# A change to a kernel

A Trainium2 kernel in raw Bass. Each change is traced through the code before it is run; then its result is given, and at the end why.

## The inputs

From the reference program:

~~~python
D_MODEL = 2048
BATCH = 1
SEQ = 256
DEPTH = 1
EPS = 1e-6
D_MIX = D_MODEL
RET_HEADS = 8
RET_DV = D_MIX // (2 * RET_HEADS)
RET_DK = RET_DV // 2
RET_CHUNK = 128
RET_W = RET_HEADS * RET_DV
NSA_HEADS = 8
NSA_GROUPS = 2
NSA_HPG = NSA_HEADS // NSA_GROUPS
NSA_DH = D_MIX // (2 * NSA_HEADS)
NSA_W = NSA_HEADS * NSA_DH
KV_W = NSA_GROUPS * NSA_DH
CMP_LEN = 32
CMP_STRIDE = 16
CMP_HIDDEN = 2 * NSA_DH
SEL_BLOCK = 64
SEL_TOPK = 16
SEL_QCHUNK = 32
WINDOW = 512
WIN_QBLOCK = 128
N_BUCKETS = 32
MAX_DISTANCE = 128
PEER_HEADS = 8
PEER_NKEYS = 128
PEER_N = PEER_NKEYS * PEER_NKEYS
PEER_DQ = 256
PEER_TOPK = 16
PEER_TOKCHUNK = 128
SPLITS = (RET_HEADS * RET_DK, RET_HEADS * RET_DK, RET_W, RET_W, NSA_W, 6 * KV_W, 3 * NSA_HEADS)
IN_COLS = 2 * RET_HEADS * RET_DK + 2 * RET_W + NSA_W + 6 * KV_W + 3 * NSA_HEADS
kernel_name = 'hybrid_retnet_nsa_peer'
_drawn_inputs = setup_inputs
def setup_inputs(seed: int = 0) -> dict:
    key = jax.random.key(seed)
    ks = jax.random.split(key, 16)
    nrm = jax.random.normal
    f32 = jnp.float32
    return {
        'x': nrm(ks[0], (BATCH, SEQ, D_MODEL), f32),
        'norm1_g': 1.0 + 0.02 * nrm(ks[1], (DEPTH, D_MODEL), f32),
        'w_in': nrm(ks[2], (DEPTH, D_MODEL, IN_COLS), f32) * D_MODEL ** -0.5,
        'rel_bias': 0.5 * nrm(ks[3], (N_BUCKETS, NSA_HEADS), f32),
        'ret_gn_g': 1.0 + 0.02 * nrm(ks[4], (DEPTH, RET_W), f32),
        'cmp_pe': 0.2 * nrm(ks[5], (DEPTH, 2, CMP_LEN, NSA_DH), f32),
        'cmp_w1': nrm(ks[6], (DEPTH, 2, CMP_LEN * NSA_DH, CMP_HIDDEN), f32) * (CMP_LEN * NSA_DH) ** -0.5,
        'cmp_w2': nrm(ks[7], (DEPTH, 2, CMP_HIDDEN, NSA_DH), f32) * CMP_HIDDEN ** -0.5,
        'nsa_out_g': 1.0 + 0.02 * nrm(ks[8], (DEPTH, NSA_W), f32),
        'w_out': nrm(ks[9], (DEPTH, D_MIX, D_MODEL), f32) * D_MIX ** -0.5,
        'norm2_g': 1.0 + 0.02 * nrm(ks[10], (DEPTH, D_MODEL), f32),
        'peer_wq': nrm(ks[11], (DEPTH, D_MODEL, PEER_HEADS * PEER_DQ), f32) * D_MODEL ** -0.5,
        'peer_subkeys': nrm(ks[12], (DEPTH, 2, PEER_NKEYS, PEER_DQ // 2), f32) * (PEER_DQ // 2) ** -0.5,
        'peer_u': nrm(ks[13], (DEPTH, PEER_N, D_MODEL), f32) * D_MODEL ** -0.5,
        'peer_v': 0.5 * nrm(ks[14], (DEPTH, PEER_N, D_MODEL), f32),
        'norm_f_g': 1.0 + 0.02 * nrm(ks[15], (D_MODEL,), f32),
    }
def setup_inputs(seed=0):
    import zlib
    import numpy as np
    out = dict(_drawn_inputs(seed))
    spreads = {}
    factors = {}
    for name, (base, spread) in spreads.items():
        noise = np.random.default_rng([zlib.crc32(name.encode()), seed]).standard_normal(out[name].shape)
        drawn = base * np.exp(spread * noise) if base else spread * noise
        out[name] = __import__('jax').numpy.asarray(drawn.astype(out[name].dtype))
    for name, factor in factors.items():
        out[name] = (out[name] * factor).astype(out[name].dtype)
    return out
~~~

## The kernel

This version passes the check below. Parts that the changes do not touch are left out, as marked.

~~~python
import math
from contextlib import ExitStack
import concourse.bass as bass
import numpy as np
from concourse import mybir
F32 = mybir.dt.float32
F32R = mybir.dt.float32r
U32 = mybir.dt.uint32
ALU = mybir.AluOpType
ACT = mybir.ActivationFunctionType
AX = mybir.AxisListType
P = 128
T = 256
D = 2048
KT = D // P
EPS = 1e-6
RET_HEADS, RET_DK = 8, 64
# ... lines 18 to 22 left out
N_BUCKETS, MAX_DISTANCE = 32, 128
# ... lines 24 to 29 left out
RAW = 4
PAIRS = 8
M_OUT1, M_OUT2, M_WQ, M_PEER = 44, 52, 60, 76
HALF = NKEYS // 2
# ... lines 34 to 36 left out
SPLIT_0 = m_v(0)
SPREAD_AT = 24
REST_COLS = 192
TD = 192
# ... lines 41 to 43 left out
GROUP = 4
ROUTED = 32
GATE_BLOCKS, BATCHES = HALF - ROUTED, TD // 8
GATED_EARLY = ROUTED
# ... lines 48 to 88 left out
WINDOWS_W = (PER_GROUP - 1) * CMP_STRIDE + P
def window_at(w): return 256 - CMP_STRIDE * (w - 8) - (CMP_LEN - 1)
def last_window(g): return min(PER_GROUP * g + PER_GROUP, WINDOWS) - 1
def constants():
# ... lines 93 to 97 left out
    half = RET_DK // 2
# ... lines 99 to 119 left out
    for g in range(4):
        part = far[0:N_BUCKETS, window_at(last_window(g)):][:, 0:WINDOWS_W]
        windows[N_BUCKETS * g:N_BUCKETS * (g + 1), 0:part.shape[1]] = part
    return base, mid, decay, onehots, windows
MID_W = 3 * NSA_HEADS + 2 * T + NSA_HEADS + 2 * CPAD
def build(nc, a, out):
    with ExitStack() as ctx:
        def sb(name, shape, dt=F32):
            return ctx.enter_context(nc.sbuf_tensor(name, shape, dt))
        def sem(name):
            return ctx.enter_context(nc.semaphore(name))
        bank = [ctx.enter_context(nc.psum_tensor(f"bank{b}", [P, 512], F32)) for b in range(8)]
        def at(name, words, shape, dt=F32):
            return nc.alloc_sbuf_tensor_at(name, shape, dt, offset=SBUF_0 + 4 * words)
        raw = at("raw", 0, [P, RAW, D])
        hi = at("hi", 8192, [P, 2, D], F32R)
        lo = at("lo", 12288, [P, 2, D], F32R)
# ... lines 137 to 145 left out
        xr = at("xr", 22528, [P, KT, 2 * TD], F32R)
        gs = at("gs", 45056, [P, 2, 2048])
        wm = at("wm", 49152, [P, 2, 2 * TD], F32R)
# ... lines 149 to 159 left out
        xn_last = at("xn_last", 52712, [P, 2, TD])
# ... lines 161 to 230 left out
        hidden = arena[:, 0:HALF * TD]
        rows_dram = nc.dram_tensor("bias_rows", (NSA_HEADS, P, BIAS_W), F32, kind="Internal").ap()
        res_dram = nc.dram_tensor("residual", (P, 4096), F32, kind="Internal").ap()
        gate_dram = nc.dram_tensor("gate_matrix", (STORED_GROUPS, P, TD, GROUP_J), F32, kind="Internal").ap()
        raw_loaded = [sem(f"raw_loaded{s}") for s in range(RAW)]
        hi_ready, lo_ready, block_done, cmp_done, acc_evacuated = (
            sem(s) for s in ("hi_ready", "lo_ready", "block_done", "cmp_done", "acc_evacuated"))
        x_loaded = [sem(f"x_loaded{x}") for x in range(4)]
        bias_in_loaded, windows_loaded, gains_loaded, base_loaded, wg_loaded, mid_loaded, decay_loaded, xres_loaded = (
            sem(s) for s in ("bias_in_loaded", "windows_loaded", "gains_loaded", "base_loaded", "wg_loaded", "mid_loaded", "decay_loaded", "xres_loaded"))
        consts_ready, act_hi_ready, act_lo_ready, sq_ready, ss_ready, log_ready, rstd_ready, xn_ready, sq_summed, sq_step, unscaled = (
            sem(s) for s in ("consts_ready", "act_hi_ready", "act_lo_ready", "sq_ready", "ss_ready", "log_ready", "rstd_ready", "xn_ready",
                             "sq_summed", "sq_step", "unscaled"))
        rows_ready, rows_copied, rows_stored, bias_loaded, cbias_ready, cbias_copied = (
            sem(s) for s in ("rows_ready", "rows_copied", "rows_stored", "bias_loaded", "cbias_ready", "cbias_copied"))
        wg_hi_ready, wg_lo_ready, gate_acc, gate_scaled, gate_turned, gate_exp, gate_step, gate_ready = (
            sem(s) for s in ("wg_hi_ready", "wg_lo_ready", "gate_acc", "gate_scaled", "gate_turned", "gate_exp", "gate_step", "gate_ready"))
        blk_ready, parts_copied, hid_turned, hid_ready, kc_acc, kc_copied, zeroed, wide_ready, vc_acc, vch_ready, v_turned, v_copied = (
            sem(s) for s in ("blk_ready", "parts_copied", "hid_turned", "hid_ready", "kc_acc", "kc_copied", "zeroed", "wide_ready", "vc_acc", "vch_ready",
                             "v_turned", "v_copied"))
        cs_acc, cstep, cexp, pc_ready, pcT_acc, pcT_copied = (
            sem(s) for s in ("cs_acc", "cstep", "cexp", "pc_ready", "pcT_acc", "pcT_copied"))
        s_acc, s_biased, s_max, s_nmax, p_exp, p_rec, p_coef, p_ready, pT_acc, pT_copied, pv_done, o_copied = (
            sem(s) for s in ("s_acc", "s_biased", "s_max", "s_nmax", "p_exp", "p_rec", "p_coef", "p_ready", "pT_acc",
                             "pT_copied", "pv_done", "o_copied"))
        halves_swapped, rot_sin, rot_cos, rotated, rv_turned, rv_copied, rv_summed, rv_centred = (
            sem(s) for s in ("halves_swapped", "rot_sin", "rot_cos", "rotated", "rv_turned", "rv_copied", "rv_summed", "rv_centred"))
        osq_ready, oss_acc, olog, orstd, mixed = (sem(s) for s in ("osq_ready", "oss_acc", "olog", "orstd", "mixed"))
        r_acc, r_decayed, y_acc, y_copied, ysq_ready, yss_acc, ylog, yrstd, silu_ready, ynorm = (
            sem(s) for s in ("r_acc", "r_decayed", "y_acc", "y_copied", "ysq_ready", "yss_acc", "ylog",
                             "yrstd", "silu_ready", "ynorm"))
        res_stored, q_scores, q_copied, route, route_exp, choices_ready, ch_turned, ch_copied = (
            sem(s) for s in ("res_stored", "q_scores", "q_copied", "route", "route_exp", "choices_ready", "ch_turned", "ch_copied"))
        exp_due, sparse_spread, acc_begun, xs_ready, picked_ready, pairs_loaded = (
            sem(s) for s in ("exp_due", "sparse_spread", "acc_begun", "xs_ready", "picked_ready", "pairs_loaded"))
# ... lines 266 to 274 stand in the diff
            sem(s) for s in ("onehots_ready", "gate_rows", "gate_evac", "res_loaded"))
        gate_stored = [sem(f"gate_stored{s}") for s in range(2)]
        gate_loaded = [sem(f"gate_loaded{s}") for s in range(2)]
        gated, wm_hi, wm_lo, half_kept, sums_done, fin_sq, fin_sum, fin_log, fin_rstd, fin_ready, gf_loaded, out_stored = (
            sem(s) for s in ("gated", "wm_hi", "wm_lo", "half_kept", "sums_done", "fin_sq", "fin_sum", "fin_log", "fin_rstd",
                             "fin_ready", "gf_loaded", "out_stored"))
# ... lines 281 to 287 left out
        def _(sp):
            def load(src, n):
                sp.dma_start(raw[:, n % RAW, :], src).then_inc(raw_loaded[n % RAW], 16)
            def load_after(src, m, s):
                sp.wait_ge(hi_ready, m + 1)
                sp.wait_ge(lo_ready, m + 1)
                sp.dma_start(raw[:, s, :], src).then_inc(raw_loaded[s], 16)
# ... lines 295 to 314 left out
            with sp.Fori(1, 4) as lap:
                for r in range(2):
                    load_after(a["w_in"][2 * lap + (PAIRS + r)], 2 * lap + (PAIRS - 2 + r), 2 * r)
                    sp.wait_ge(cmp_done, 2 * lap + (r - 1))
                    sp.dma_start(raw[:, 2 * r + 1, :], a["cmp_w1"][2 * lap + r]).then_inc(raw_loaded[2 * r + 1], 16)
            for s in range(RAW):
                if s % 2:
                    sp.wait_ge(cmp_done, 7 + s // 2)
                    sp.dma_start(raw[:, s, :], a["w_in"][16 + s]).then_inc(raw_loaded[s], 16)
                else:
                    load_after(a["w_in"][16 + s], 14 + s // 2, s)
            with sp.Fori(5, W_IN_TILES // RAW) as lap:
                for s in range(RAW):
                    load_after(a["w_in"][RAW * lap + s], RAW * lap + (s - RAW), s)
# ... lines 329 to 333 left out
            with sp.Fori(1, KT // RAW) as lap:
                for s in range(RAW):
                    load_after(a["w_out"][RAW * lap + s], RAW * lap + (M_OUT1 - RAW + s), s)
            with sp.Fori(0, KT // RAW) as lap:
                for s in range(RAW):
                    load_after(a["wq"][RAW * lap + s], RAW * lap + (M_WQ - RAW + s), s)
            def load_after_block(src, done, s):
                sp.wait_ge(block_done, done)
                sp.dma_start(raw[:, s, :], src).then_inc(raw_loaded[s], 16)
            def load_after_v(src, done, s):
                sp.wait_ge(v_lo_ready, done)
                sp.dma_start(raw[:, s, :], src).then_inc(raw_loaded[s], 16)
            for half in range(2):
# ... lines 347 to 353 stand in the diff
                    with sp.Fori(1, HALF // RAW) as lap:
                        for s in range(RAW):
                            load_after_block(a["u"][RAW * lap + s], RAW * lap + (m_u(0) - RAW + s + 1), s)
                def load_v(mv, s):
# ... lines 358 to 364 stand in the diff
                first = 0 if half == 0 else HALF // GROUP_J - GATED_EARLY // GROUP_J
                for q in range(early):
                    for r in range(GROUP_J):
                        load_v(GROUP_J * q + r, r % RAW)
                        if half == 0 and q == 0 and r == 3:
                            sp.wait_ge(gate_rows, BATCHES)
                            sp.wait_ge(res_stored, 16)
                            sp.dma_start(res_back[:, :], res_dram).then_inc(res_loaded, 16)
                    if q == 1:
                        for s in range(2):
                            sp.wait_ge(gate_stored[s], 16 * (TD // 32))
# ... lines 376 to 384 left out
            sp.wait_ge(block_done, m_v(1) + 8)
# ... lines 386 to 400 left out
        def _(pool):
# ... lines 402 to 404 left out
            pool.wait_ge(block_done, PAIRS)
            for part in range(2):
                first = P * (1 - part)
                skew = bass.AP(tensor=rows_dram.tensor, offset=P - 1 + first,
                               ap=[[BIAS_W - 1, P], [P * BIAS_W, NSA_HEADS], [1, P * (part + 1)]])
                pool.dma_start(bias[:, :, P * part:P * part + P * (part + 1)], skew).then_inc(bias_loaded, 16)
            pool.wait_ge(acc_evacuated, RK + 4)
# ... lines 412 to 415 left out
            pool.wait_ge(acc_evacuated, M_WQ)
            pool.dma_start(res_dram, res).then_inc(res_stored, 16)
            pool.wait_ge(picked_ready, 1)
            for part in range(2):
                pool.dma_start(pairs[TS * part:TS * (part + 1), :, :],
                               picked[TS:P, :, PAIR_TILES * part:PAIR_TILES * (part + 1)]).then_inc(pairs_loaded, 16)
# ... lines 422 to 436 left out
            for b in range(PAIRS_LISTED, 4 * HALF):
# ... lines 438 to 445 left out
                if ahead:
                    pool.wait_ge(block_done, M_PEER + b - 1 - GATHER_LEAD)
# ... lines 448 to 452 left out
        def _(pe):
# ... lines 454 to 458 left out
            def weights_block(m, s, others=0, act_count=0, grain=4, x=act, beside=None):
                pe.wait_ge(hi_ready, m + 1)
                pe.wait_ge(lo_ready, m + 1)
                if not (isinstance(m, int) and m < 2):
                    pe.wait_ge(acc_evacuated, m - (others + 1))
                for k in range(KT):
# ... lines 465 to 467 left out
                    w = slice(k * P, (k + 1) * P)
                    last = product(bank[s % 2][:, 0:T], hi[:, s % 2, w], lo[:, s % 2, w], x[:, k, 0:T], x[:, k, T:2 * T],
                                   k == 0, k == KT - 1)
                    if k == KT - 1:
                        last.then_inc(block_done, 1)
                    if beside:
                        beside(k)
            def w_out_block(m, s, k0, act_count=0):
                pe.wait_ge(hi_ready, m + 1)
                pe.wait_ge(lo_ready, m + 1)
                pe.wait_ge(acc_evacuated, m - 1)
                for f in range(2):
                    for k in range(8):
# ... lines 481 to 483 left out
                        w = slice((8 * f + k) * P, (8 * f + k + 1) * P)
                        last = product(bank[s % 2][:, f * T:(f + 1) * T], hi[:, s % 2, w], lo[:, s % 2, w],
                                       act[:, k0 + k, 0:T], act[:, k0 + k, T:2 * T], k == 0, k == 7)
                last.then_inc(block_done, 1)
            rows = N_BUCKETS + 1
            pe.wait_ge(windows_loaded, 32)
            for x in range(PER_GROUP):
                for g in range(4):
                    w = PER_GROUP * g + x
                    if w < WINDOWS:
                        z, part = window_at(w) - window_at(last_window(g)), slice(N_BUCKETS * g, N_BUCKETS * (g + 1))
                        last = mm(bank[3 + g][:, x * 8:x * 8 + 8], windows[part, z:z + P], rb_groups[part, :], start=True, stop=True)
# ... lines 496 to 509 left out
            for k in range(KT):
                mm(bank[7][0:48, T:2 * T], wg_r[:, k, 0:48], act[:, k, 0:T], start=(k == 0), stop=False, skip_group_check=True)
                last = mm(bank[7][0:24, T:2 * T], wg_r[:, k, 0:24], act[:, k, T:2 * T], start=False, stop=(k == KT - 1),
                          skip_group_check=True)
# ... lines 514 to 524 left out
            for j in range(8):
# ... lines 526 to 528 left out
                for l in range(8):
                    at, x = (CMP_LEN * kind + 8 * q + l) * 30, 32 * (l % 4)
                    last = mm(bank[7][x:x + 30, 2 * P * kind:2 * P * (kind + 1)], blk_flat[:, at:at + 30],
                              raw[:, slot, l * 2 * P:(l + 1) * 2 * P], start=(q == 0 and l < 4), stop=(q == 3 and l >= 4),
                              skip_group_check=True)
# ... lines 534 to 593 left out
            def r_scores(h):
                part = slice(RET_DK * (h % 2), RET_DK * (h % 2 + 1))
                q, k, dst = tile(RQ + h // 2)[part, :], tile(RK + h // 2)[part, :], bank[2 + h % 2]
# ... lines 597 to 672 left out
            weights_block(M_WQ, 0, act_count=KT + 6, grain=2, x=h_parts)
# ... lines 674 to 680 left out
            for s in range(1, RAW):
                weights_block(M_WQ + s, s, x=h_parts)
            with pe.Fori(1, KT // RAW) as lap:
                for s in range(RAW):
                    weights_block(RAW * lap + (M_WQ + s), s, x=h_parts)
            def u_block(r, s):
                pe.wait_ge(raw_loaded[s], (r - s) * (16 // RAW) + 16 * ((m_u(0) + 8) // RAW + 1))
                pe.wait_ge(acc_evacuated, r + (M_PEER - 1))
                for k in range(KT):
                    last = mm(bank[s % 2][:, 0:TD], raw[:, s, k * P:(k + 1) * P], xn[:, k, 0:TD], start=(k == 0), stop=(k == KT - 1))
                last.then_inc(block_done, 1)
            def u_split_block(r, s, opening=False):
                if opening:
                    pe.wait_ge(half_kept, r + 1)
                    pe.wait_ge(xr_lo, KT)
# ... lines 696 to 711 stand in the diff
                u_block(r, r)
                if r == 0:
                    pe.wait_ge(decay_loaded, 32)
                    pe.wait_ge(acc_evacuated, M_PEER)
                    for x in range(8):
                        tt, g0 = 1 - x // 4, 4 * (x % 4)
# ... lines 718 to 723 left out
                if r == 1:
                    pe.wait_ge(acc_begun, 4)
                    for c in range(4):
                        for j in range(4):
                            k = 4 * c + j
                            for part in range(2):
                                last = mm(bank[4 + c][TS * part:TS * (part + 1), j * P:(j + 1) * P], xn[:, k, TD:T], ident,
                                          start=True, stop=True)
                    last.then_inc(sparse_spread, 1)
                if r == 0:
                    pe.wait_ge(q_copied, 6)
                    for c in range(4):
                        if c == 2:
                            pe.wait_ge(q_copied, 8)
                        for j in range(4):
                            k = 4 * c + j
                            for part in range(2):
                                last = mm(bank[(4, 5, 2, 3)[c]][TS * part:TS * (part + 1), j * P:(j + 1) * P],
                                          res[:, k * T + TD:(k + 1) * T], ident, start=True, stop=True)
                        last.then_inc(sparse_spread, 1)
            with pe.Fori(1, ROUTED // RAW) as lap:
                for s in range(RAW):
                    u_block(RAW * lap + s, s)
# ... lines 747 to 764 left out
            for half in range(2):
                if half:
                    for r in range(RAW):
                        u_split_block(r, r, opening=(r < 2))
                    with pe.Fori(1, HALF // RAW) as lap:
                        for s in range(RAW):
                            u_split_block(RAW * lap + s, s)
                else:
                    pe.wait_ge(gate_evac, BATCHES)
                    pe.wait_ge(gate_applied, BATCHES)
                def v_block(mv, s, opening=False, closing=False):
                    pe.wait_ge(wm_hi, mv + (HALF * half + 1))
# ... lines 777 to 821 stand in the diff
                        if dc % 2 == 0:
                            pe.wait_ge(fold_even, dc // 2 + 1)
                            pe.wait_ge(fold_odd, dc // 2 + 1)
                        last = mm(bank[4 + dc // 2][TS * (dc % 2):TS * (dc % 2 + 1), :], fold_rows, fold_in[:, dc * 512:(dc + 1) * 512],
                                  start=True, stop=True)
                    last.then_inc(folded, 1)
                for s in range(RAW):
                    v_block(s, s, opening=(s == 0))
                if half == 0:
                    pe.wait_ge(res_loaded, 16)
                    for dc in range(4):
                        for j in range(4):
                            k = 4 * dc + j
                            mm(bank[dc][:, j * P:(j + 1) * P], res_back[:, k * T:k * T + P],
                               ident, start=False, stop=False, skip_group_check=True)
                    for dc in range(4):
                        for j in range(4):
                            k, x = 4 * dc + j, j % 2
                            last = mm(bank[4 + dc][TS * x:TS * (x + 1), j * P:(j + 1) * P], res_back[:, k * T + P:k * T + TD],
                                      ident, start=False, stop=False, skip_group_check=True)
                    last.then_inc(res_added, 1)
                with pe.Fori(1, HALF // RAW - 1) as lap:
                    for s in range(RAW):
                        v_block(RAW * lap + s, s)
                for s in range(RAW):
                    v_block(HALF - RAW + s, s, closing=(s == RAW - 1))
# ... lines 848 to 852 left out
        def _(ac):
            do = nc.scalar.activation
            def round_block(m, s, raw_slot, laps):
                ac.wait_ge(raw_loaded[raw_slot], 16 * laps)
                if not (isinstance(m, int) and m < 2):
                    ac.wait_ge(block_done, m - 1)
                do(hi[:, s % 2, :], raw[:, raw_slot, :], ACT.Copy).then_inc(hi_ready, 1)
# ... lines 860 to 862 left out
            def round_lap(m, lap, s, base_lap):
                ac.wait_ge(raw_loaded[s], 16 * lap + 16 * base_lap)
                ac.wait_ge(block_done, m - 1)
                do(hi[:, s % 2, :], raw[:, s, :], ACT.Copy).then_inc(hi_ready, 1)
# ... lines 867 to 879 left out
            for k in range(KT):
                if k % 4 == 0:
                    ac.wait_ge(x_loaded[k // 4], 16)
                do(act[:, k, 0:T], hT[:, k * T:(k + 1) * T], ACT.Copy, scale=g1[:, k:k + 1]).then_inc(act_hi_ready, 1)
            for m in range(1, PAIRS):
# ... lines 885 to 887 left out
                if m == 2:
# ... lines 889 to 891 left out
                    do(head_rows, bank[2][0:NSA_HEADS, 0:BIAS_W], ACT.Copy).then_inc(rows_copied, 1)
                    ac.wait_ge(wg_loaded, 16)
                    do(wg_r[:, :, 0:24], wg, ACT.Copy).then_inc(wg_hi_ready, 1)
# ... lines 895 to 902 left out
            with ac.Fori(0, 4) as lap:
                for r in range(2):
                    ac.wait_ge(raw_loaded[2 * r], 16 * lap + 16 * (PAIRS // RAW + 1))
                    ac.wait_ge(block_done, 2 * lap + (PAIRS + r - 1))
                    do(hi[:, r, :], raw[:, 2 * r, :], ACT.Copy).then_inc(hi_ready, 1)
# ... lines 908 to 911 left out
            for x in range(0, P, 32):
                do(hid_parts[x:x + 30, :], bank[7][x:x + 30, :], ACT.Copy).then_inc(parts_copied, 1)
# ... lines 914 to 917 left out
            do(kc[:, 0:30], bank[4][:, 0:30], ACT.Copy).then_inc(kc_copied, 1)
            ac.wait_ge(cbias_copied, 7)
            for tt in range(2):
                ac.wait_ge(v_turned, tt + 1)
                do(v_tok[:, tt, :], bank[2 + tt][:, :], ACT.Copy).then_inc(v_copied, 1)
# ... lines 923 to 930 left out
            def copy_pT(u):
# ... lines 932 to 934 left out
                do(ptw[:, u % 2, :], bank[4 + u % 2][:, 0:3 * P], ACT.Copy).then_inc(pT_copied, 1)
            def copy_o(h):
                ac.wait_ge(pv_done, 2 * h + 2)
                do(tile(NQ + h), bank[6 + h % 2][:, 0:T], ACT.Copy).then_inc(o_copied, 1)
            for m in range(UNIT0, M_OUT2):
                round_static(m)
                if m == M_OUT1:
                    ac.wait_ge(mixed, 8)
                    ac.wait_ge(block_done, W_IN_TILES)
                    for k in range(0, 8, 2):
                        do(act[:, 8 + k:10 + k, 0:T], tile(NQ + k, 2).rearrange("p (k t) -> p k t", k=2), ACT.Copy).then_inc(act_hi_ready, 1)
# ... lines 946 to 949 left out
                if m == UNIT0 + 1:
                    ac.wait_ge(pcT_acc, 1)
                    do(pcT, bank[7][:, 0:T], ACT.Copy).then_inc(pcT_copied, 1)
# ... lines 953 to 962 left out
                if m in (TURN_V + 1, TURN_V + 2):
                    ac.wait_ge(rot_sin, 4)
                    for half in range(2):
                        tt = m - TURN_V - 1
                        ac.wait_ge(rv_turned, 2 * tt + half + 1)
                        do(rv_tok[:, tt, half * 512:(half + 1) * 512], bank[4 + half][:, :], ACT.Copy).then_inc(rv_copied, 1)
# ... lines 969 to 976 left out
                if 0 <= i < 4:
                    for h in (2 * i, 2 * i + 1):
                        ac.wait_ge(y_acc, h + 1)
                        do(tile(RV + h), bank[4 + h % 2][:, 0:T], ACT.Copy).then_inc(y_copied, 1)
# ... lines 981 to 983 left out
                if i == 1:
                    ac.wait_ge(acc_evacuated, W_IN_TILES)
# ... lines 986 to 994 left out
                if i == 7:
                    ac.wait_ge(ynorm, 16)
                    do(act[:, 0:8, 0:T], tile(RV, 8).rearrange("p (k t) -> p k t", k=8), ACT.Copy).then_inc(act_hi_ready, 1)
            nc.scalar.preload_act_table_set("natural_log_exp_and_others")
            def round_h(c):
                for k in (2 * c, 2 * c + 1):
                    last = do(h_parts[:, k, 0:T], res[:, k * T:(k + 1) * T], ACT.Copy, scale=g2[:, k:k + 1])
# ... lines 1002 to 1004 left out
            for c in range(8):
                round_static(M_OUT2 + c)
                if c:
                    ac.wait_ge(acc_evacuated, M_OUT2 + c)
                    round_h(c - 1)
                    square_h(c - 1)
            round_static(M_WQ)
            ac.wait_ge(acc_evacuated, M_WQ)
            round_h(7)
            round_static(M_WQ + 1)
# ... lines 1015 to 1017 left out
            for s in range(2, RAW):
                round_static(M_WQ + s)
            with ac.Fori(1, KT // RAW) as lap:
                for s in range(RAW):
                    round_lap(RAW * lap + (M_WQ + s), lap, s, (M_WQ + 8) // RAW + 1)
            def hidden_block(r):
                ac.wait_ge(block_done, m_u(0) + r + 1)
                do(hidden[:, r * TD:(r + 1) * TD], bank[r % 2][:, 0:TD], ACT.Gelu_apprx_tanh).then_inc(acc_evacuated, 1)
            def hidden_gelu(r):
                ac.wait_ge(u_summed, r + 1)
                cols = hidden[:, r * TD:(r + 1) * TD]
                do(cols, cols, ACT.Gelu_apprx_tanh).then_inc(acc_evacuated, 1)
            def pair_gelus(b):
                for q in gelus_at(b):
                    ac.wait_ge(dots_ready, GROUP * (q + 1))
                    cols = hcol[:, GROUP * q:GROUP * (q + 1)]
                    do(cols, cols, ACT.Gelu_apprx_tanh).then_inc(hcol_ready, 1)
            for x in range(8):
                ac.wait_ge(q_scores, x + 1)
                do(sc[:, 1 - x // 4, 4 * (x % 4):4 * (x % 4) + 4, :].rearrange("p g k -> p (g k)"),
                   bank[2 + x % 6][:, :], ACT.Copy).then_inc(q_copied, 1)
            for c in range(4):
                ac.wait_ge(sparse_spread, c + 1)
                do(acc[:, c * 512:(c + 1) * 512], bank[(4, 5, 2, 3)[c]][:, :], ACT.Copy, scale=0.5).then_inc(acc_begun, 1)
            ac.wait_ge(res_stored, 16)
            hidden_block(0)
            ac.wait_ge(sparse_spread, 5)
            for c in range(4):
                do(xs[:, c * 512:(c + 1) * 512], bank[4 + c][:, :], ACT.Copy).then_inc(xs_ready, 1)
# ... lines 1047 to 1059 stand in the diff
                    ac.wait_ge(wm_lo, SPREAD_AT - 1)
                if k >= 5:
                    ac.wait_ge(xr_lo, min(k, math.ceil(1.5 * k - 6.5)))
                src = xn_last[:, k - KT + 2, :] if k >= KT - 2 else xn[:, k, 0:TD]
                do(xr[:, k, 0:TD], src, ACT.Copy).then_inc(xr_hi, 1)
            def gate_copy(b):
# ... lines 1066 to 1068 left out
                for x in range(2):
                    dst = gs[:, b // 2 % 2, 0:STORED_GROUPS * 16 * GROUP_J].rearrange("p (g t j) -> p t g j", g=STORED_GROUPS, t=16)
                    t0 = 8 * (b % 2) + 4 * x
                    late = bank[4 + 2 * (b % 2) + x][:, :].rearrange("p (t n) -> p t n", t=4)[:, :, GATED_EARLY:NKEYS]
                    last = do(dst[:, t0:t0 + 4, :, :], late.rearrange("p t (g j) -> p t g j", j=GROUP_J), ACT.Copy)
                last.then_inc(gate_evac, 1)
            def round_gated(half, mv):
                weights = hidden[:, mv * TD:(mv + 1) * TD]
# ... lines 1077 to 1082 stand in the diff
                    round_split(0)
                    ac.wait_ge(gate_applied, BATCHES)
                    round_gated(0, 0)
                hidden_block(r)
                pair_gelus(r)
                if r == EXP_SPARSE or r == EXP_DENSE:
# ... lines 1089 to 1091 left out
                if r == ROUTED:
                    ac.wait_ge(ch_turned, 1)
                    for part in range(3):
                        do(choiceT[:, part, :], bank[2 + part // 2][:, (part % 2) * T:(part % 2 + 1) * T], ACT.Copy).then_inc(ch_copied, 1)
                if ROUTED + 2 <= r < ROUTED + 2 + BATCHES:
                    gate_copy(r - ROUTED - 2)
            for half in range(2):
# ... lines 1099 to 1116 left out
                        do(squares[0:TS, 0:D], fin_third, ACT.Square, accum_out=small[0:TS, 8:9]).then_inc(fin_sq, 1)
                        ac.wait_ge(fin_sq, 1)
                        rsqrt(small[0:TS, 8:9], small[0:TS, 9:10], D, fin_log, fin_rstd, 1, rows=TS)
                if half == 0:
                    round_split(HALF)
                    for x in range(2):
# ... lines 1123 to 1129 stand in the diff
            for dc in (0, 2):
                ac.wait_ge(sums_done, dc + 2)
                do(fold_in[:, dc * 512:(dc + 1) * 512], bank[4 + dc][:, :], ACT.Copy).then_inc(fold_even, 1)
            for dc in range(2):
                ac.wait_ge(fin_added, dc + 1)
                square(fin_first[:, dc * 512:(dc + 1) * 512], dc)
            ac.wait_ge(sums_done, 8)
            square(bank[2][:, :], 2)
            ac.wait_ge(block_done, m_v(1) + HALF)
# ... lines 1139 to 1147 left out
        def _(dv):
            vec = nc.vector
            def rest_block(m, s, raw_slot):
                dv.wait_ge(hi_ready, m + 1)
                vec.tensor_tensor(lo[:, s % 2, :], raw[:, raw_slot, :], hi[:, s % 2, :].bitcast(F32), ALU.subtract).then_inc(lo_ready, 1)
            def rest_static(m):
                rest_block(m, m, raw_at(m) % RAW)
            def rest_act(hi_count, k0, k1, src):
                dv.wait_ge(act_hi_ready, hi_count)
                vec.tensor_tensor(act[:, k0:k1, T:2 * T], src, act[:, k0:k1, 0:T].bitcast(F32), ALU.subtract).then_inc(act_lo_ready, 1)
            def scaled(m, s, dst):
                dv.wait_ge(block_done, m + 1)
                vec.tensor_tensor(dst, bank[s % 2][:, 0:T], rstd[:, :], ALU.mult).then_inc(acc_evacuated, 1)
# ... lines 1161 to 1164 left out
            for k in range(KT):
# ... lines 1166 to 1168 left out
                vec.scalar_tensor_tensor(out=act[:, k, T:2 * T], in0=hT[:, k * T:(k + 1) * T], scalar=g1[:, k:k + 1],
                                         in1=act[:, k, 0:T].bitcast(F32), op0=ALU.mult, op1=ALU.subtract).then_inc(act_lo_ready, 1)
            def unscaled_block(m):
                dv.wait_ge(block_done, m + 1)
                vec.tensor_copy(tile(m), bank[m % 2][:, 0:T]).then_inc(acc_evacuated, 1)
            for m in range(1, PAIRS):
# ... lines 1175 to 1183 left out
                if m == 4:
                    dv.wait_ge(rstd_ready, 1)
                    scaled(2, 2, tile(2))
                    dv.wait_ge(acc_evacuated, 2)
# ... lines 1188 to 1194 left out
                if m == 3:
                    dv.wait_ge(wg_loaded, 16)
                    dv.wait_ge(wg_hi_ready, 1)
                    vec.tensor_tensor(wg_r[:, :, 24:48], wg, wg_r[:, :, 0:24].bitcast(F32), ALU.subtract).then_inc(wg_lo_ready, 1)
# ... lines 1199 to 1211 left out
                if m == 7:
# ... lines 1213 to 1216 left out
                    for tt in range(2):
                        for g in range(4):
                            w0, w1 = max(PER_GROUP * g, 8 * (1 - tt)), min(last_window(g) + 1, 8 * (1 - tt) + NCMP)
                            if w0 < w1:
                                seen_at = slice(w0 - 8 * (1 - tt), w1 - 8 * (1 - tt))
# ... lines 1222 to 1225 left out
                    for kind in range(2):
                        for g in range(GROUPS):
                            dv.wait_ge(acc_evacuated, (KC, VC)[kind] + g + 1)
                            rows_of = tile((KC, VC)[kind] + g).rearrange("p (c l) -> p l c", l=CMP_STRIDE)
                            for lh in range(2):
                                ls = slice(16 * lh, 16 * lh + 16)
# ... lines 1232 to 1234 left out
            with dv.Fori(0, 4) as lap:
                for r in range(2):
                    rest_block(2 * lap + (PAIRS + r), r, 2 * r)
                    scaled(2 * lap + (PAIRS + r - 1), r - 1, proj[:, bass.ds(2 * T * lap + (PAIRS + r - 1) * T, T)])
# ... lines 1239 to 1319 left out
            def add_residual(m, s, where):
                dv.wait_ge(block_done, m + 1)
                vec.tensor_tensor(where, bank[s % 2][:, :], where, ALU.add).then_inc(acc_evacuated, 1)
# ... lines 1323 to 1383 left out
            def rest_h(c):
                dv.wait_ge(act_hi_ready, KT + 6 + c)
                for k in (2 * c, 2 * c + 1):
                    last = vec.scalar_tensor_tensor(out=h_parts[:, k, T:2 * T], in0=res[:, k * T:(k + 1) * T], scalar=g2[:, k:k + 1],
                                                    in1=h_parts[:, k, 0:T].bitcast(F32), op0=ALU.mult, op1=ALU.subtract)
# ... lines 1389 to 1409 left out
            for s in range(1, RAW):
                rest_static(M_WQ + s)
                if s == 1:
                    dv.wait_ge(rstd_ready, 2)
                scaled(M_WQ + s - 1, s - 1, qT[:, (s - 1) * T:s * T])
                normalise((0, 5, 10)[s - 1], (5, 10, KT)[s - 1])
            with dv.Fori(1, KT // RAW) as lap:
                for s in range(RAW):
                    rest_block(RAW * lap + (M_WQ + s), s, s)
                    scaled(RAW * lap + (M_WQ + s - 1), s - 1, qT[:, bass.ds(RAW * T * lap + (s - 1) * T, T)])
            scaled(M_PEER - 1, 1, qT[:, (KT - 1) * T:KT * T])
# ... lines 1421 to 1426 left out
            def pair_item():
# ... lines 1428 to 1433 left out
                if kind == "v" and j % GROUP == 0:
                    q = j // GROUP
                    dv.wait_ge(hcol_ready, q + 1)
                    cols = slice(GROUP * q, GROUP * (q + 1))
                    vec.tensor_tensor(wcol[:, cols], hcol[:, cols], pair_gates[:, cols], ALU.mult).then_inc(wcol_ready, 1)
# ... lines 1439 to 1469 left out
            def route_tokens(tt, items):
# ... lines 1471 to 1492 left out
                vec.tensor_tensor(gates, cs[:, tt], cs[:, tt, :, 0:1].to_broadcast([P, PH, PK]), ALU.subtract).then_inc(exp_due, 1)
                cols = slice(tt * P, (tt + 1) * P)
                step(vec.tensor_scalar(cab_u[:, 0, cols], ci[:, cols], 4, None, ALU.logical_shift_right))
                step(vec.tensor_scalar(cab_u[:, 1, cols], ci[:, cols], 15, None, ALU.bitwise_and))
                routed()
                step(vec.tensor_copy(cab[:, :, cols], cab_u[:, :, cols]))
                routed()
                for side in range(2):
                    step(vec.tensor_tensor(pick[:, tt], cab[:, side, cols].unsqueeze(2).to_broadcast([P, P, PK]),
# ... lines 1502 to 1536 left out
            def apply_gates(b):
                dv.wait_ge(gate_rows, b + 1)
                for x in range(2):
                    t0 = 8 * b + 4 * x
                    rows = bank[4 + 2 * (b % 2) + x][:, :].rearrange("p (t n) -> p n t", t=4)[:, 0:GATED_EARLY, :]
                    part = hidden[:, 0:GATED_EARLY * TD].rearrange("p (n t) -> p n t", t=TD)[:, :, t0:t0 + 4]
                    last = vec.tensor_tensor(part, rows, part, ALU.mult)
                last.then_inc(gate_applied, 1)
            dv.wait_ge(acc_evacuated, M_PEER + GATED_EARLY)
            for b in range(BATCHES):
                onehots(b)
                if b:
                    apply_gates(b - 1)
# ... lines 1550 to 1560 stand in the diff
                                  AX.X, ALU.add).then_inc(u_summed, 1)
            def spread_rest(k):
                src = xn_last[:, k - KT + 2, :] if k >= KT - 2 else xn[:, k, 0:TD]
                dv.wait_ge(xr_hi, k + 1)
                vec.tensor_tensor(xr[:, k, TD:2 * TD], src, xr[:, k, 0:TD].bitcast(F32), ALU.subtract).then_inc(xr_lo, 1)
# ... lines 1566 to 1575 stand in the diff
                    x = mv + HALF * half - GATED_EARLY
                    if x >= 0:
                        g, r = x // GROUP_J % 2, x % GROUP_J
                        if r == 0:
                            dv.wait_ge(gate_loaded[g], 16 * (x // (2 * GROUP_J) + 1))
                        if x >= 2:
                            dv.wait_ge(wm_lo, x - 1 + GATED_EARLY)
                        dv.wait_ge(acc_evacuated, M_PEER + HALF * half + min(mv + 2, HALF))
                        gated_rows = wmt[:, (mv % 2) * TD:(mv % 2 + 1) * TD]
# ... lines 1585 to 1594 stand in the diff
                    if half == 0 and 0 <= mv - SPREAD_AT - 1 < KT:
                        spread_rest(mv - SPREAD_AT - 1)
                    dv.wait_ge(wm_hi, mv + (HALF * half + 1))
                    both = wm[:, mv % 2, :]
                    vec.tensor_tensor(both[:, 2 * P:3 * P], gated_rows[:, 0:P], both[:, 0:P].bitcast(F32), ALU.subtract)
                    vec.tensor_tensor(both[:, P + TS:2 * P], gated_rows[:, P:TD], both[:, P:P + TS].bitcast(F32),
                                      ALU.subtract).then_inc(wm_lo, 1)
# ... lines 1602 to 1606 left out
            for dc in (1, 3):
                dv.wait_ge(sums_done, dc + 2)
                vec.tensor_copy(fold_in[:, dc * 512:(dc + 1) * 512], bank[4 + dc][:, :]).then_inc(fold_odd, 1)
            for dc in range(2):
                dv.wait_ge(sums_done, dc + 6)
# ... lines 1612 to 1624 left out
def kernel(x, norm1_g, w_in, rel_bias, ret_gn_g, cmp_pe, cmp_w1, cmp_w2, nsa_out_g, w_out, norm2_g, peer_wq,
# ... lines 1626 to 1633 left out
    def cols(g):
# ... lines 1635 to 1639 left out
    arrays = {
# ... lines 1641 to 1643 left out
        "gains": c(_np.concatenate([cols(norm1_g), cols(norm2_g), cols(ret_gn_g), cols(nsa_out_g)], 1)),
# ... lines 1645 to 1664 left out
~~~

## The check

Each version is built for the chip and then run in the instruction-level simulator with its race detector on. The run must end, and the outputs must be finite and agree with the reference within bounds. A version can fail by a data race, a semaphore race, a deadlock, NaN or inf, wrong values, a read of memory that it has not written, or a refusal by the build. The simulator fills memory that was never written with NaN and refuses most reads of bytes that still belong to an earlier tile. The race detector takes semaphore waits and drains, with what follows from them, as order. Queue order serves between TensorE's matmuls and transposes, except in the row-tile case below; on another engine it does not order a compute instruction's write after an earlier compute instruction's read, whatever the distance. It also counts as data races, when nothing orders them, two engines on one PSUM bank and 32-partition quadrant, reads included; two matmuls from different row tiles of one tiling mode into one bank and quadrant; and two Pool instructions in which different Q7 cores both read or both write the same 16 partitions, the cores being counted from each operand's start partition. A wait on an engine's compute instruction covers its earlier compute instructions. Most reads of SBUF or PSUM bytes last written under another tensor's name are refused, padding included.

## Change 1, to the kernel above

~~~diff
--- before.py
+++ after.py
@@ -266,9 +266,10 @@
         rows_fetched = [sem(f"rows_fetched{b}") for b in range(4)]
         dots_ready, hcol_ready, wcol_ready, acc_step, res_added, acc_folded = (
             sem(s) for s in ("dots_ready", "hcol_ready", "wcol_ready", "acc_step", "res_added", "acc_folded"))
-        v_hi_ready, v_lo_ready, v_half_done = (sem(s) for s in ("v_hi_ready", "v_lo_ready", "v_half_done"))
+        v_hi_ready, v_lo_ready, hi_used = (sem(s) for s in ("v_hi_ready", "v_lo_ready", "hi_used"))
         xr_hi, xr_lo, u_summed = (sem(s) for s in ("xr_hi", "xr_lo", "u_summed"))
         gate_applied = sem("gate_applied")
+        bank_kept = sem("bank_kept")
         fold_even, fold_odd, folded, fin_added, fin_ss = (
             sem(s) for s in ("fold_even", "fold_odd", "folded", "fin_added", "fin_ss"))
         onehots_ready, gate_rows, gate_evac, res_loaded = (
@@ -347,7 +348,7 @@
                 if half:
                     with sp.Fori(0, HALF // RAW) as lap:
                         for s in range(RAW):
-                            load_after_v(a["u"][RAW * lap + (HALF + s)], 2 * RAW * lap + 2 * (HALF - RAW + s + 1), s)
+                            load_after_v(a["u"][RAW * lap + (HALF + s)], RAW * lap + (HALF - RAW + s + 1), s)
                 else:
                     for s in range(RAW):
                         load_after(a["u"][s], M_PEER - RAW + s, s)
@@ -358,7 +359,7 @@
                     if half == 0 and mv < RAW:
                         load_after_block(a["v"][:, mv, :], m_v(0) - RAW + mv + 1, s)
                     else:
-                        load_after_v(a["v"][:, mv + HALF * half, :], 2 * (mv + 2 * HALF * half - RAW + 1), s)
+                        load_after_v(a["v"][:, mv + HALF * half, :], mv + 2 * HALF * half - RAW + 1, s)
                 def load_gates(q, g):
                     sp.dma_start(gs[:, g, 0:TD * GROUP_J], gate_dram[q].rearrange("i t j -> i (t j)")).then_inc(gate_loaded[g], 16)
                 early = GATED_EARLY // GROUP_J if half == 0 else 0
@@ -696,16 +697,16 @@
                 else:
                     pe.wait_ge(u_summed, r - 1)
                 acc_bank = bank[s % 2]
+                pe.wait_ge(v_hi_ready, r + (HALF + 1))
                 for k in range(KT):
-                    if k % 8 == 0:
-                        pe.wait_ge(v_hi_ready, 2 * r + (2 * HALF + k // 8 + 1))
-                        pe.wait_ge(v_lo_ready, 2 * r + (2 * HALF + k // 8 + 1))
                     w = slice(k * P, (k + 1) * P)
-                    mm(acc_bank[:, 0:2 * TD], hi[:, s % 2, w], xr[:, k, :], start=(k == 0), stop=False, skip_group_check=True)
+                    last = mm(acc_bank[:, 0:2 * TD], hi[:, s % 2, w], xr[:, k, :], start=(k == 0), stop=False, skip_group_check=True)
+                last.then_inc(hi_used, 1)
+                pe.wait_ge(v_lo_ready, r + (HALF + 1))
+                for k in range(KT):
+                    w = slice(k * P, (k + 1) * P)
                     last = mm(acc_bank[:, 0:REST_COLS], lo[:, s % 2, w], xr[:, k, 0:REST_COLS], start=False, stop=(k == KT - 1),
                               skip_group_check=True)
-                    if k == 7:
-                        last.then_inc(v_half_done, 1)
                 last.then_inc(block_done, 1)
             pe.wait_ge(xn_ready, KT)
             for r in range(RAW):
@@ -777,45 +778,56 @@
                     pe.wait_ge(wm_lo, mv + (HALF * half + 1))
                     w, vh, vl = wm[:, s % 2, :], hi[:, s % 2, :], lo[:, s % 2, :]
                     whole, packed, rest = w[:, 0:P], w[:, P:2 * P], w[:, 2 * P:3 * P]
-                    def split_loaded(part):
-                        pe.wait_ge(v_hi_ready, 2 * mv + (4 * HALF * half + 1 + part))
-                        pe.wait_ge(v_lo_ready, 2 * mv + (4 * HALF * half + 1 + part))
-                    def second_tile(dc):
+                    def rounded_ready():
+                        pe.wait_ge(v_hi_ready, mv + (2 * HALF * half + 1))
+                    def rest_ready():
+                        pe.wait_ge(v_lo_ready, mv + (2 * HALF * half + 1))
+                    def rounded_second(dc):
                         cols = slice(dc * 512, (dc + 1) * 512)
                         mm(bank[4 + dc][:, :], packed, vh[:, cols], start=opening and half == 0, stop=False, skip_group_check=True)
+                    def rest_second(dc):
+                        cols = slice(dc * 512, (dc + 1) * 512)
                         return mm(bank[4 + dc][0:TS, :], packed[:, 0:TS], vl[:, cols], start=False, stop=closing, skip_group_check=True)
-                    def first_tile(dc):
+                    def rounded_first(dc):
                         cols = slice(dc * 512, (dc + 1) * 512)
-                        mm(bank[dc][:, :], whole, vl[:, cols], start=opening and (half == 0 or dc < 2), stop=False, skip_group_check=True)
-                        mm(bank[dc][:, :], whole, vh[:, cols], start=False, stop=False, skip_group_check=True)
-                        return mm(bank[dc][:, :], rest, vh[:, cols], start=False, stop=closing, skip_group_check=True)
+                        mm(bank[dc][:, :], whole, vh[:, cols], start=opening and (half == 0 or dc < 2), stop=False, skip_group_check=True)
+                        return mm(bank[dc][:, :], rest, vh[:, cols], start=False, stop=False, skip_group_check=True)
+                    def rest_first(dc):
+                        cols = slice(dc * 512, (dc + 1) * 512)
+                        return mm(bank[dc][:, :], whole, vl[:, cols], start=False, stop=closing, skip_group_check=True)
+                    rounded_ready()
                     if closing and half:
+                        rest_ready()
                         for dc in range(4):
-                            if dc % 2 == 0:
-                                split_loaded(dc // 2)
-                            second_tile(dc).then_inc(sums_done, 1)
+                            rounded_second(dc)
+                            rest_second(dc).then_inc(sums_done, 1)
                         for dc in range(4):
-                            last = first_tile(dc)
+                            rounded_first(dc)
+                            last = rest_first(dc)
                             if dc < 3:
                                 last.then_inc(sums_done, 1)
                             if dc == 1:
                                 fold_second_tiles()
                     else:
-                        for part in range(2):
-                            split_loaded(part)
-                            for dc in (2 * part, 2 * part + 1):
-                                second_tile(dc)
-                            if opening and part == 0:
-                                if half:
-                                    pe.wait_ge(u_summed, HALF)
-                                else:
-                                    pe.wait_ge(acc_evacuated, M_PEER + HALF)
-                            for dc in (2 * part, 2 * part + 1):
-                                last = first_tile(dc)
-                                if closing and dc == 0:
-                                    last.then_inc(sums_done, 1)
-                            if part == 0:
-                                last.then_inc(v_half_done, 1)
+                        for dc in range(4):
+                            rounded_second(dc)
+                        if opening:
+                            if half:
+                                pe.wait_ge(u_summed, HALF)
+                            else:
+                                pe.wait_ge(acc_evacuated, M_PEER + HALF)
+                        for dc in range(4):
+                            last = rounded_first(dc)
+                        last.then_inc(hi_used, 1)
+                        rest_ready()
+                        for dc in range(4):
+                            rest_second(dc)
+                        for dc in range(4):
+                            last = rest_first(dc)
+                            if closing and dc == 0:
+                                last.then_inc(sums_done, 1)
+                            if closing and dc == 1:
+                                last.then_inc(bank_kept, 1)
                     last.then_inc(block_done, 1)
                 def fold_second_tiles():
                     for dc in range(4):
@@ -1047,13 +1059,11 @@
             def round_split(n):
                 s, m = n % RAW, SPLIT_0 + n
                 ac.wait_ge(raw_loaded[s], 16 * ((m + 8) // RAW + 1))
-                for part in range(2):
-                    if part == 0 and n >= 2:
-                        ac.wait_ge(v_half_done, n - 1)
-                    else:
-                        ac.wait_ge(block_done, m - 1)
-                    cols = slice(part * 1024, (part + 1) * 1024)
-                    do(hi[:, s % 2, cols], raw[:, s, cols], ACT.Copy).then_inc(v_hi_ready, 1)
+                if n >= 2:
+                    ac.wait_ge(hi_used, n - 1)
+                else:
+                    ac.wait_ge(block_done, M_WQ + KT)
+                do(hi[:, s % 2, :], raw[:, s, :], ACT.Copy).then_inc(v_hi_ready, 1)
             def spread_xn(k):
                 if k == 0:
                     ac.wait_ge(res_added, 1)
@@ -1077,6 +1087,8 @@
                 if half or mv >= GATED_EARLY:
                     ac.wait_ge(gated, mv + (HALF * half + 1) - GATED_EARLY)
                     weights = wmt[:, (mv % 2) * TD:(mv % 2 + 1) * TD]
+                if half or mv >= 2:
+                    ac.wait_ge(block_done, SPLIT_0 + 2 * HALF * half + mv - 1)
                 do(wm[:, mv % 2, 0:TD], weights, ACT.Copy).then_inc(wm_hi, 1)
             for r in range(1, HALF):
                 if r == HALF - 1:
@@ -1123,7 +1135,7 @@
                         if x == 0:
                             ac.wait_ge(sums_done, 1)
                         else:
-                            ac.wait_ge(v_half_done, HALF)
+                            ac.wait_ge(bank_kept, 1)
                         do(kept[x], bank[x][:, :], ACT.Copy).then_inc(half_kept, 1)
             def square(src, x):
                 do(squares[:, x * 512:(x + 1) * 512], src, ACT.Square, accum_out=small[:, x:x + 1]).then_inc(fin_sq, 1)
@@ -1550,11 +1562,11 @@
                 items_to(items_by(ROUTED + b - 1))
             apply_gates(BATCHES - 1)
             items_to(items_by(HALF - 1))
-            def rest_split(n, part):
-                cols = slice(part * 1024, (part + 1) * 1024)
-                dv.wait_ge(v_hi_ready, 2 * n + part + 1)
-                vec.tensor_tensor(lo[:, n % 2, cols], raw[:, n % RAW, cols], hi[:, n % 2, cols].bitcast(F32),
-                                  ALU.subtract).then_inc(v_lo_ready, 1)
+            def rest_split(n):
+                dv.wait_ge(v_hi_ready, n + 1)
+                if n >= 2:
+                    dv.wait_ge(block_done, SPLIT_0 + n - 1)
+                vec.tensor_tensor(lo[:, n % 2, :], raw[:, n % RAW, :], hi[:, n % 2, :].bitcast(F32), ALU.subtract).then_inc(v_lo_ready, 1)
             def sum_u(r):
                 dv.wait_ge(block_done, m_u(1) + r + 1)
                 vec.tensor_reduce(hidden[:, r * TD:(r + 1) * TD], bank[r % 2][:, 0:2 * TD].rearrange("p (a t) -> p t a", a=2),
@@ -1566,10 +1578,9 @@
             for half in range(2):
                 if half:
                     for r in range(HALF):
-                        rest_split(HALF + r, 0)
                         if r >= 2:
                             sum_u(r - 2)
-                        rest_split(HALF + r, 1)
+                        rest_split(HALF + r)
                         items_to(items_by(2 * HALF + r - 1))
                 for mv in range(HALF):
                     gated_rows = hidden[:, mv * TD:(mv + 1) * TD]
@@ -1585,10 +1596,9 @@
                         vec.tensor_tensor(gated_rows, hidden[:, mv * TD:(mv + 1) * TD],
                                           gs[:, g, 0:TD * GROUP_J].rearrange("p (t j) -> p t j", j=GROUP_J)[:, :, r],
                                           ALU.mult).then_inc(gated, 1)
-                    rest_split(2 * HALF * half + mv, 0)
                     if half and mv < 2:
                         sum_u(HALF - 2 + mv)
-                    rest_split(2 * HALF * half + mv, 1)
+                    rest_split(2 * HALF * half + mv)
                     if half == 0 and mv == SPREAD_AT - 2:
                         for k in range(2):
                             vec.tensor_copy(xn_last[:, k, :], xn[:, KT - 2 + k, 0:TD])
~~~

### Trace

1. Hunks in order.
   - Semaphores: `v_half_done` goes; `hi_used` and `bank_kept` come.
   - SP: `u` and `v` load thresholds on `v_lo_ready` are halved (one count per block, formerly two).
   - PE `u_split_block`: 16 products with `hi`, then `hi_used`, then the `v_lo_ready` wait, then 16 products with `lo`.
   - PE `v_block`: products on `vh` into banks 4-7 and 0-3, `hi_used`, then products on `vl`; `bank_kept` at closing `dc == 1`.
   - ACT `round_split`: one full-width copy into `hi[:, n % 2, :]`, behind `hi_used`.
   - ACT `round_gated`: new `block_done` wait.
   - ACT kept copy of bank 1: now behind `bank_kept`.
   - DVE `rest_split`: one full-width subtract, with a `block_done` wait for n >= 2.
   - DVE loops: `sum_u` now comes before the single `rest_split`.

2. Numbering. Splits run n = 0..63 (half 0 `v`), 64..127 (`u`), 128..191 (half 1 `v`), with HALF = 64. `v_hi_ready` and `v_lo_ready` reach n+1 after split n. PE waits: `v` block mv uses mv+1 or mv+129; `u` block r uses r+65. These agree. `hi_used` gains one per block, half 0's closing block included, since only `closing and half` skips it. It therefore stands at 64 after half 0 and 65 after `u` block 0. The last round, n = 191, waits for 190, which blocks 0..189 supply.

3. Loads. Split n reuses raw slot n % 4 after `v_lo_ready >= n - 3`, so `rest_split(n-4)` has finished reading. That subtract waited for `v_hi_ready` n-3, so ACT's read is finished too. For n = 64 the threshold is 61; for n = 132 it is 129. This closes.

4. `lo` reuse. `rest_split(n)` waits `block_done >= SPLIT_0 + n - 1`, so block n-2 is complete, its `lo` products included. n = 64 waits for block 62; n = 2 waits for block 0. This closes by that line.

5. `wm` reuse. The second-part `block_done` wait formerly inside `round_split` is gone. The new line `ac.wait_ge(block_done, SPLIT_0 + 2 * HALF * half + mv - 1)` covers block mv-2 at mv = 2 and mv = 63. In half 1 at mv = 0 it requires block 126, far past half 0's last use of `wm`. This closes.

6. PSUM. `bank[0]` and `bank[1]` end with `rest_first(0)` and `rest_first(1)`, which carry `sums_done` and `bank_kept`; ACT reads bank 0 or 1 while PE works on higher banks. `u` blocks 0 and 1 wait for `half_kept` r+1. Later `u` blocks wait `u_summed >= r - 1`, so `sum_u(r-2)` has read the shared bank. The `start` flag moved to the first product on each bank, now the `vh` one, so accumulation is intact. `sums_done` is 1 after half 0, then 5 after the second tiles and 8 after `dc == 2`, matching its readers.

7. `hi` reuse against PE. `round_split(n)` waits `hi_used >= n - 1`, so PE has finished reading block n-2's `hi`. For n < 2, `block_done >= M_WQ + KT` covers the query blocks' reads. PE's side closes.

8. `hi` reuse against DVE. `rest_split(n-2)` also reads `hi[:, n % 2, :]`. Does anything hold ACT's copy for n behind that read? The old chain did: `v_half_done` and `block_done` came from products that had waited for `v_lo_ready`. Now `hi_used` is incremented before PE waits for `v_lo_ready`, so the direct chain is cut and another must be found.

9. `v` blocks. Before `rounded_ready()`, PE still executes `pe.wait_ge(wm_lo, mv + (HALF * half + 1))`. DVE issues that `wm_lo` instruction after `rest_split` of the same mv, and a wait on an engine's compute instruction covers its earlier compute instructions. So `hi_used` from a `v` block implies its `rest_split` is done. Cases n = 2, n = 65 (partner 63) and n = 130 (partner 128) are ordered.

10. `u` blocks. There is no `wm_lo` wait. Take r = 0, split 64. ACT writes `hi[:, 0, :]` and raises `v_hi_ready` to 65. Two consumers become free: PE's hi products, and DVE's `rest_split(64)`, which reads `hi[:, 0, :]`. PE's block 0 waits for `half_kept` 1, `xr_lo` 16 and `v_hi_ready` 65. None is incremented after `rest_split(64)`: `xr_lo` comes from half 0's `spread_rest`, and `half_kept` from ACT. Its sixteenth hi product raises `hi_used` to 65.

11. ACT's `round_split(66)` then needs `hi_used >= 65` and raw slot 2 loaded. That load needs `v_lo_ready >= 63`, which is `rest_split(62)`. The copy writes `hi[:, 0, :]`. Neither wait reaches `rest_split(64)`, whose own `v_lo_ready` increment to 65 is awaited only by PE's later lo products and by split 68's load. This leaves a write after read, ACT against DVE, unordered. Engines run independently, ordered only by semaphores, as the Trainium skill states in its architecture overview.

12. Could another ACT wait close it? ACT's half 1 loop is among the lines left out. `hidden_gelu(j)` waits for `u_summed >= j + 1`, and `sum_u(j)` sits in DVE iteration j+2, ahead of that iteration's `rest_split`. In the passing code `sum_u(r-2)` followed the first half of `rest_split(HALF + r)`, which needed `round_split(HALF + r)`. So on ACT `hidden_gelu(r-2)` must come after `round_split(HALF + r)`, and the latest gelu that can precede it is `hidden_gelu(r-3)`. That one, if placed there, covers `rest_split(HALF + r - 2)` for r >= 3, since `sum_u(r-3)` follows it in DVE's order.

13. For r = 2 the covering gelu would be `hidden_gelu(-1)`, which does not exist. `hidden_gelu(0)` cannot precede `round_split(66)`, by step 12. So split 66 against 64 has no cover from the `u` sums. A `pair_gelus` call could wait for a dot product issued after `rest_split(64)`, but the schedule deciding that is left out. The kept copies between rounds 64 and 66 wait on PE semaphores only, and those lead back to half 0's DVE work.

14. Deadlock. `sum_u(r-2)` now precedes `rest_split(HALF + r)` and needs block r-2, whose `lo` came from iteration r-2. Block r needs `sum_u(r-2)`, which does not need block r. At half 1's `v` start, `sum_u(62)` needs block 126, whose inputs were issued in `u` iteration 62. No cycle appears.

15. Weighing. Counts, banks, `lo`, `wm` and raw slots close. The fault met first is `hi[:, 0, :]`: DVE's `rest_split(64)` reads what ACT's `round_split(66)` overwrites, with `hi_used` signalled ahead of the `lo` wait. The missing order holds on every schedule and a detector that works from waits should report it; only an unseen dot-product wait could hide it. The forecast is a data race.

Verdict before the run: it fails with a data race (chance of passing: 14 in 100).

### Result

The version failed with a data race.

~~~text
RaceCondition: Single-core race (core 0)
WRITE(hi_50) without proper synchronization with prior op READ(hi_50) which is DVE instruction #1298, but this WRITE is only synchronized with DVE instructions through #1297.
Prior Instruction I-11753 : DVE TensorTensor wait:S[block_done]>=203 out=[dt.float32r@lo_51_set:[[4096, 128], [1, 2048]]] in=[dt.float32@raw_49_set:[[8192, 128], [1, 2048]], dt.float32@hi_50_set:[[4096, 128], [1, 2048]]] op=AluOpType.subtract  update:S[v_lo_ready]++1
Current Instruction I-8700 : ACT Activation wait:S[hi_used]>=65 out=[dt.float32r@hi_50_set:[[4096, 128], [1, 2048]]] in=[dt.float32@raw_49_set+4096:[[8192, 128], [1, 2048]], 0, 1, 0] func=ActivationFunctionType.Copy  update:S[v_hi_ready]++1
~~~

## Trying a fix

Steps 10 and 11 found this fault. DVE's subtract waiting `block_done` >= 203 is `rest_split(64)`; ACT's copy waiting `hi_used` >= 65 is `round_split(66)`. ACT is covered through DVE #1297, not #1298. `round_split` must itself wait for that subtract, whatever the block kind.

~~~diff
--- before.py
+++ after.py
@@ -1062,4 +1062,5 @@
                 if n >= 2:
                     ac.wait_ge(hi_used, n - 1)
+                    ac.wait_ge(v_lo_ready, n - 1)
                 else:
                     ac.wait_ge(block_done, M_WQ + KT)
~~~

`v_lo_ready` reaches n - 1 with `rest_split(n - 2)`, so for n = 66 the count 65 covers the reported read. The new risk is a deadlock, but the passing kernel's second-half round waited for the whole of block n - 2, which itself needed that subtract, so the wait asks no more of ACT's order. A second fault in left-out lines, hidden behind this race, is the larger doubt. Chance of passing: 86 in 100.

The patched version passed the check.

The run confirms that the added wait closes the race and brings no deadlock and no second fault in this check; the patched version was not run on a chip. It cures the fault: the copy now follows DVE's read. `v` blocks had that order already through `wm_lo`, so nothing there is lost, and the early `hi_used` stays. The wait need not stand in `round_split` itself: raising `hi_used` in `u_split_block` on a `lo` product would also put the subtract before the copy, but would give up the early signal there (not run).

## Why change 1 failed

The rule that decides the case comes from the check: a write after another engine's read needs an order made by semaphore waits or drains, and a signal vouches only for what is ordered before it. In the passing kernel `v_half_done` and `block_done` were raised by products behind the `v_lo_ready` waits, so the subtract on each half of `hi` had finished before ACT wrote that half. The Trainium skill's architecture overview calls unsynchronised access to the same memory a real hazard. On a chip a late subtract would use the wrong `hi` and spoil `lo` (not run).

The trace in hindsight. The forecast was right. Steps 10 and 11 decided it, and they hold: the pair of instructions and the `hi_used` value they name are those of the message. Steps 12 and 13 rested partly on ACT's left-out half 1 loop and the `pair_gelus` schedule. The result settles that doubt for this pair only. It does not test the cover that step 12 argued for later splits, and the patched version no longer depends on it. The trace named no second fault, and the run of the patched version showed none.

To carry over. When a release signal for a shared buffer is moved ahead of a wait, list every engine that reads the buffer and check that the new signal, or another wait of the writer, still follows each read, here DVE's subtract as well as PE's products. Test the first trips of a loop whose blocks lack the waits, such as `wm_lo`, that cover the other loop.
